# A change to a kernel

A Trainium2 kernel in raw Bass. Each change is traced through the code before it is run; then its result is given, and at the end why.

## The inputs

From the reference program:

~~~python
D_MODEL = 1024
BATCH = 1
SEQ = 256
DEPTH = 1
GRID_W = 64
NA_HEADS = 8
NA_HEAD_DIM = 64
NA_ROWS = 8
NA_COLS = 16
SWA_Q_HEADS = 8
SWA_KV_HEADS = 2
SWA_HEAD_DIM = 64
SWA_WINDOW = 128
SWA_BLOCK = 128
ROPE_THETA = 10000.0
N_EXPERTS = 32
TOP_K = 4
D_FF_EXPERT = 1024
SWIGLU_LIMIT = 7.0
SWIGLU_ALPHA = 1.702
EXPERT_BLOCK = 256
RMS_EPS = 1e-5
NA_WIDTH = NA_HEADS * NA_HEAD_DIM
SWA_Q_WIDTH = SWA_Q_HEADS * SWA_HEAD_DIM
SWA_KV_WIDTH = SWA_KV_HEADS * SWA_HEAD_DIM
IN_SIZES = (NA_WIDTH, NA_WIDTH, NA_WIDTH, SWA_Q_WIDTH, SWA_KV_WIDTH, SWA_KV_WIDTH, D_MODEL, D_MODEL)
D_IN = sum(IN_SIZES)
IN_SPLITS = tuple(int(v) for v in np.cumsum(IN_SIZES)[:-1])
kernel_name = 'hybrid_natten_swa_moe_encoder'
_drawn_inputs = setup_inputs
def setup_inputs(seed: int = 0) -> dict:
    key = jax.random.key(seed)
    ks = jax.random.split(key, 18)
    f32 = jnp.float32
    def nrm(k, shape, scale):
        return jax.random.normal(k, shape, f32) * scale
    return {
        'x': nrm(ks[0], (BATCH, SEQ, D_MODEL), 1.0),
        'norm1_g': 1.0 + nrm(ks[1], (DEPTH, D_MODEL), 0.02),
        'w_in': nrm(ks[2], (DEPTH, D_MODEL, D_IN), D_MODEL ** -0.5),
        'b_in': nrm(ks[3], (DEPTH, D_IN), 0.02),
        'na_rpb': nrm(ks[4], (DEPTH, NA_HEADS, 2 * NA_ROWS - 1, 2 * NA_COLS - 1), 0.5),
        'swa_sinks': nrm(ks[5], (DEPTH, SWA_Q_HEADS), 1.0),
        'w_up_a': nrm(ks[6], (DEPTH, NA_WIDTH, D_MODEL), NA_WIDTH ** -0.5),
        'w_up_b': nrm(ks[7], (DEPTH, SWA_Q_WIDTH, D_MODEL), SWA_Q_WIDTH ** -0.5),
        'w_out': nrm(ks[8], (DEPTH, D_MODEL, D_MODEL), D_MODEL ** -0.5),
        'norm2_g': 1.0 + nrm(ks[9], (DEPTH, D_MODEL), 0.02),
        'w_router': nrm(ks[10], (DEPTH, D_MODEL, N_EXPERTS), D_MODEL ** -0.5),
        'b_router': nrm(ks[11], (DEPTH, N_EXPERTS), 0.01),
        'w1': nrm(ks[12], (DEPTH, N_EXPERTS, D_MODEL, 2 * D_FF_EXPERT), D_MODEL ** -0.5),
        'b1': nrm(ks[13], (DEPTH, N_EXPERTS, 2 * D_FF_EXPERT), 0.02),
        'w2': nrm(ks[14], (DEPTH, N_EXPERTS, D_FF_EXPERT, D_MODEL), D_FF_EXPERT ** -0.5),
        'b2': nrm(ks[15], (DEPTH, N_EXPERTS, D_MODEL), 0.02),
        'final_g': 1.0 + nrm(ks[16], (D_MODEL,), 0.02),
    }
def setup_inputs(seed=0):
    import zlib
    import numpy as np
    out = dict(_drawn_inputs(seed))
    spreads = {}
    factors = {'swa_sinks': 64.0,
     'b1': 14.988,
     'b2': 17.365,
     'final_g': 23.39,
     'norm1_g': 3.84,
     'norm2_g': 4.646,
     'b_router': 5.13}
    for name, (base, spread) in spreads.items():
        noise = np.random.default_rng([zlib.crc32(name.encode()), seed]).standard_normal(out[name].shape)
        drawn = base * np.exp(spread * noise) if base else spread * noise
        out[name] = __import__('jax').numpy.asarray(drawn.astype(out[name].dtype))
    for name, factor in factors.items():
        out[name] = (out[name] * factor).astype(out[name].dtype)
    return out
~~~

## The kernel

This version passes the check below. Parts that the changes do not touch are left out, as marked.

~~~python
from contextlib import ExitStack
import numpy as np
import concourse.bass as bass
from concourse import mybir
F32 = mybir.dt.float32
BF16 = mybir.dt.bfloat16
I32 = mybir.dt.int32
ALU = mybir.AluOpType
ACT = mybir.ActivationFunctionType
AX = mybir.AxisListType
P = 128
D = 1024
T = 256
MT = T // P
KD = D // P
GRID_W, ROWS, NA_ROWS, NA_COLS = 64, 4, 8, 16
HEADS, DH = 8, 64
NA_W = HEADS * DH
KV_HEADS = 2
WINDOW = 128
THETA = 10000.0
E, TOPK, FF = 32, 4, 1024
LIMIT, ALPHA, EPS = 7.0, 1.702, 1e-5
D_IN = 3 * NA_W + NA_W + 2 * KV_HEADS * DH + 2 * D
SCALE = DH ** -0.5
CW = 256
SLOT_F = 2048
SLOTS = 12
N_IN = D_IN // CW
N_UP = 4
# ... lines 31 to 40 stand in the diff
OVER_MAX = T * TOPK // (CAP + 1)
NBC = E + OVER
DR = 6
# ... lines 44 to 47 left out
_W_KEPT = [("ident", P), ("before", P), ("slot", P), ("over", OVER), ("expert", 1), ("groups", PARTS * E), ("fold", E)]
_W_ATTN = [("rot", P), ("dup", 2 * P), ("dup_rot", 2 * P), ("cos", T), ("sin", T), ("na_mask", GRID_W),
           ("swa_mask", MT * T)]
KEPT_W, ATTN_W = (sum(w for _, w in part) for part in (_W_KEPT, _W_ATTN))
CONST = {}
# ... lines 53 to 57 left out
def shape_constants():
    c = np.zeros((P, CONST_W), np.float32)
    half = DH // 2
# ... lines 61 to 79 left out
    first = np.clip(col - NA_COLS // 2, 0, GRID_W - NA_COLS)[:, None]
# ... lines 81 to 93 left out
class Chain:
    def __init__(self, eng, sem):
        self.eng, self.sem, self.base, self.n = eng, sem, 0, 0
    def link(self, ins):
        ins.then_inc(self.sem, 1)
        self.n += 1
        self.eng.wait_ge(self.sem, self.base + self.n)
def build_block(nc, consts, vec_in, xT_in, norm1_g, w_in, b_in, na_rpb, swa_sinks, w_up_a, w_up_b, w_out,
                norm2_g, w_router, b_router, w1, b1, w2, b2, final_g, out):
    with ExitStack() as ctx:
        def sb(name, shape, dt=F32):
# ... lines 105 to 167 stand in the diff
        minus_half = sb("minus_half", [P, MT])
        ssq = sb("ssq", [P, 3, MT])
        msq = sb("msq", [P, 3, MT])
        rstd = sb("rstd", [P, 3, MT])
        mx = sb("mx", [P, 2, 2])
# ... lines 173 to 179 stand in the diff
        neg_top = sb("neg_top", [P, MT])
# ... lines 181 to 194 stand in the diff
        over = sb("over", [E, OVER])
        ctrl = sb("ctrl", [1, OVER + 1], I32)
        b1_pick = sb("b1_pick", [PARTS * E, CAP], BF16)
        bank = ctx.enter_context(nc.psum_tensor("bank", [P, 8, 512], F32))
# ... lines 199 to 202 left out
        first_landed = [sem(f"first_chunk_landed{n}") for n in range(2)]
        xg1_ready, square_done, sq_sum_ready = sem("xg1_ready"), sem("square_done"), sem("sq_sum_ready")
# ... lines 205 to 218 stand in the diff
        ones_set, ssq_act = sem("ones_set"), sem("ssq_act")
        msq_ready, rstd_ready = sem("msq_ready"), sem("rstd_ready")
        proj_read_dve, proj_read_act = sem("proj_read_dve"), sem("proj_read_act")
        masked_bias, rope_done, rope_ready = sem("masked_bias"), sem("rope_done"), sem("rope_ready")
        scores_done, max_ready, exp_ready = sem("scores_done"), sem("max_ready"), sem("exp_ready")
        prob_ready, probT_done, probT_ready = sem("prob_ready"), sem("probT_done"), sem("probT_ready")
        o_done, o_ready, sig_ready = sem("o_done"), sem("o_ready"), sem("sig_ready")
        merged_ready, out_block_done = sem("merged_ready"), sem("out_block_done")
        x2T_ready, x2_sq_ready, x2_sum_ready = sem("x2T_ready"), sem("x2_sq_ready"), sem("x2_sum_ready")
        x2_turned, x2n_ready, wr_ready, x2_ssq_done = sem("x2_turned"), sem("x2n_ready"), sem("wr_ready"), sem("x2_ssq_done")
        logT_done, logT_ready, log_done = sem("logT_done"), sem("logT_ready"), sem("log_done")
# ... lines 230 to 234 left out
        gate_ready, sigm_ready, hid_ready = sem("gate_ready"), sem("sigm_ready"), sem("hid_ready")
        hidT_done, hidT_ready = sem("hidT_done"), sem("hidT_ready")
        scatT_done, scatT_ready, down_ready, scatter_done = sem("scatT_done"), sem("scatT_ready"), sem("down_ready"), sem("scatter_done")
        y_done, out_ready, out_stored = sem("y_done"), sem("out_ready"), sem("out_stored")
        def C(name):
            at = CONST[name]
            if at.start < KEPT_W:
                return cst[:, at]
            return attn_cst[:, at.start - KEPT_W:at.stop - KEPT_W]
        def slot_of(chunk):
# ... lines 245 to 259 stand in the diff
        UNIT_C = [5, 6, 7, 8, 12, 13, 14, 15]
        TURN_C = [6, 7, 8, 9, 13, 14, 15, 16]
# ... lines 262 to 267 left out
        FIRST = [slice(0, 2), slice(2, 4), slice(4, KD)]
        BG, BU, BX, BH = 0, 1, 2, 3
        BY, LOG, LOGN, SSQ, RANK = 4, 1, 2, 0, 0
        def bcast(v, at, n):
# ... lines 272 to 276 left out
        def _(sp):
            for n, ks in enumerate(FIRST):
                cols = slice(ks.start * CW, ks.stop * CW)
                sp.dma_start(xT[:, ks, :], xT_in[:, ks, :]).then_inc(xT_landed[n], 16)
                sp.dma_start(ring[:, 0, cols], w_in[0][:, cols]).then_inc(first_landed[n] if n < 2 else landed[0], 16)
            def chunk_source(n):
                if n < N_IN:
                    return w_in[n]
                n -= N_IN
                if n < N_UP:
# ... lines 287 to 293 stand in the diff
                if n == 2:
                    sp.dma_start(attn_cst, consts[:, KEPT_W:]).then_inc(consts_landed, 16)
                    sp.dma_start(cst[:, P:], consts[:, P:KEPT_W]).then_inc(kept_consts_landed, 16)
                if n == 3:
                    sp.dma_start(tables[:], na_rpb).then_inc(bias_landed, 16)
# ... lines 299 to 334 stand in the diff
            with sp.If(n_over > 0):
# ... lines 336 to 349 stand in the diff
            pool.memset(ones[:], 1.0).then_inc(ones_set, 1)
            pool.memset(minus_half[:], -0.5).then_inc(pool_step, 1)
            pool.wait_ge(pool_step, 1)
            def power(n, tiles, count):
                pool.wait_ge(msq_ready, count)
                pool.tensor_tensor(rstd[:, n, tiles], msq[:, n, tiles], minus_half[:, tiles], ALU.pow).then_inc(rstd_ready, 1)
            power(0, slice(0, MT), 1)
            pool.wait_ge(bias_landed, 16)
            pool.wait_ge(consts_landed, 16)
            for hd in range(HEADS):
                v = na_bias[:, hd, :].rearrange("p (a c) -> p a c", c=GRID_W)
                mask = C("na_mask").rearrange("p (o c) -> p o c", o=1).to_broadcast([P, DR, GRID_W])
                pool.tensor_tensor(v, v, mask, ALU.add).then_inc(masked_bias, 1)
            pool.wait_ge(kept_consts_landed, 16)
            pool.tensor_copy(before_16[:], C("before")).then_inc(consts_16, 1)
# ... lines 365 to 369 left out
        def _(pe):
            def project_first():
# ... lines 372 to 380 left out
                last.then_inc(chunk_used, 1)
# ... lines 382 to 387 left out
            def spread_scale():
# ... lines 389 to 391 left out
                last.then_inc(scale_done, 1)
            def project(c):
# ... lines 394 to 399 left out
                pe.wait_ge(landed[slot_of(c)], landings(c))
# ... lines 401 to 422 left out
                last.then_inc(chunk_used, 1)
            def scores(u):
# ... lines 425 to 437 left out
                last.then_inc(scores_done, 1)
# ... lines 439 to 452 left out
            def attend(u):
# ... lines 454 to 457 left out
                if u:
                    pe.wait_ge(o_ready, u)
# ... lines 460 to 464 left out
                last.then_inc(o_done, 1)
            def rotate():
                pe.wait_ge(consts_landed, 16)
                pe.wait_ge(proj_read_dve, GATE_C)
                pe.wait_ge(o_ready, 4)
# ... lines 470 to 490 left out
            for n in range(N_UP):
                c, branch = N_IN + n, n % 2
                if n == 0:
                    pe.wait_ge(o_ready, 4)
                    pe.wait_ge(max_ready, UNITS)
                if n == 1:
                    pe.wait_ge(o_ready, UNITS)
                    pe.wait_ge(proj_read_act, N_IN - 2 - GATE_C)
                if n == 2:
                    pe.wait_ge(proj_read_act, N_IN - GATE_C)
                w = ring[:, slot_of(c), :].rearrange("p (k n) -> p k n", n=512)
                pe.wait_ge(landed[slot_of(c)], landings(c))
# ... lines 503 to 506 left out
                last.then_inc(chunk_used, 1)
            def out_block(b, ks):
                c = N_IN + N_UP + b // 2
                w = ring[:, slot_of(c), :].rearrange("p (k n) -> p k n", n=CW)
                if ks[0] == 0:
                    pe.wait_ge(landed[slot_of(c)], landings(c))
# ... lines 513 to 519 left out
                if ks[-1] == KD - 1:
                    last.then_inc(chunk_used if b % 2 else out_block_done, 1)
            def turn_x2(b):
# ... lines 523 to 526 left out
                if b % 4 == 3:
                    last.then_inc(x2_turned, 1)
            def router_product(half):
                pe.wait_ge(wr_ready, 1)
                pe.wait_ge(x2T_ready, 4 * half + 4)
# ... lines 532 to 536 left out
            first, second = list(range(0, 4)), list(range(4, KD))
# ... lines 538 to 547 left out
            def square_product(b):
# ... lines 549 to 552 left out
                if b == KD - 1:
                    last.then_inc(x2_ssq_done, 1)
# ... lines 555 to 559 left out
            pe.wait_ge(kept_consts_landed, 16)
# ... lines 561 to 564 left out
            last.then_inc(log_done, 1)
# ... lines 566 to 576 left out
            last.then_inc(count_done, 1)
            def gather():
# ... lines 579 to 585 stand in the diff
                    last = pe.transpose(quarter(dst)[:, j, :], src(j), C("ident"))
                last.then_inc(done, 1)
            turn_gathered = lambda: turn(BX, lambda j: xg[:, j * P:(j + 1) * P], 4, xgT_done)
            def add_b2():
                pe.wait_ge(b2_landed, 4 * 16)
                for m in range(MT):
                    for a in range(2):
                        rows = slice(E * (2 * m + a), E * (2 * m + a + 1))
                        pe.matmul(bank[:, BY + 2 * m + a, :], shareT[rows, m * P:(m + 1) * P],
                                  b2_sb[rows, a * 512:(a + 1) * 512], start=False, stop=False, skip_group_check=True)
# ... lines 596 to 617 left out
            def scatter(closes=False):
                for m in range(MT):
                    for a in range(2):
                        rows = slice(CAP * a, CAP * (a + 1))
                        last = pe.matmul(bank[:, BY + 2 * m + a, :], scatT[rows, m * P:(m + 1) * P], down_s[rows, :],
# ... lines 623 to 627 left out
            parts = [(BG, 0), (BG, 1), (BU, 0), (BU, 1)]
            LIST_K = [2, 4, 6]
            TURN_F = 4
            def add_b1(b):
                pe.wait_ge(b1_pick_ready, b + 1)
                pe.wait_ge(scatT_ready, b + 1)
# ... lines 634 to 651 stand in the diff
                    if first and k in LIST_K:
                        list_blocks(LIST_K.index(k))
                if first:
                    add_b2()
                if not first:
                    pe.wait_ge(down_ready, b)
                    scatter()
                pe.wait_ge(pick_ready, b + 2)
                gather()
                pe.wait_ge(hid_ready, b + 1)
                turn(BH, lambda j: hid[:, j * P:(j + 1) * P], 4, hidT_done)
                pe.wait_ge(pick_g_ready, b + 1)
                turn(BU, lambda m: pick_g[:, m, :], MT, scatT_done)
                pe.wait_ge(hidT_ready, b + 1)
# ... lines 666 to 674 stand in the diff
                        turn_gathered()
# ... lines 676 to 682 stand in the diff
            pe.sem_inc(scatT_done, 1)
# ... lines 684 to 687 left out
            pe.wait_ge(b1_split, 1)
# ... lines 689 to 704 stand in the diff
            pe.wait_ge(scatT_ready, n_over + (E + 1))
            scatter(closes=True)
        @block.vector
        def _(dve):
            ch = Chain(dve, dve_step)
            def norm1():
                dve.wait_ge(vec_landed, 16)
                for n, ks in enumerate(FIRST):
                    dve.wait_ge(xT_landed[n], 16)
                    for k in range(ks.start, ks.stop):
                        g1 = vec[:, D_IN // P + k:D_IN // P + k + 1]
                        dve.tensor_scalar(xg1[:, k, :], xT[:, k, :], g1, None, ALU.mult).then_inc(xg1_ready, 1)
                dve.wait_ge(square_done, 3)
                dve.tensor_reduce(sq_sum, square[:].rearrange("p k t -> p t k"), AX.X, ALU.add).then_inc(sq_sum_ready, 1)
                dve.wait_ge(ssq_done, 1)
                dve.tensor_scalar(msq[:, 0, :], bank[:, BQ, 0:MT], 1.0 / D, EPS, ALU.mult, ALU.add).then_inc(msq_ready, 1)
# ... lines 721 to 725 left out
                dve.wait_ge(scale_done, 1)
                dve.wait_ge(xg1_ready, KD)
                ch.link(dve.tensor_copy(kraw[:], half_(BR)[:, 0, :]))
                scale = kraw[:].rearrange("p (o t) -> p o t", o=1).to_broadcast([P, 2, T])
                for k in range(0, KD, 2):
                    dve.tensor_tensor(hT[:, k:k + 2, :], xg1[:, k:k + 2, :], scale, ALU.mult).then_inc(hT_scaled, 2)
            norm1()
            def read_projection(c):
                dve.wait_ge(chunk_used, c + 1)
# ... lines 735 to 756 left out
            def rotary():
                two = lambda n: C(n).rearrange("p (o t) -> p o t", o=1).to_broadcast([P, 2, T])
                dve.wait_ge(rope_done, 1)
                for b in range(2):
                    q = qbT[:, 2 * b:2 * b + 2, :]
                    dve.tensor_tensor(rtmp[:], half_(BT + b), two("sin"), ALU.mult)
                    ch.link(dve.tensor_tensor(q, q, two("cos"), ALU.mult))
                    ch.link(dve.tensor_tensor(q, q, rtmp[:], ALU.add))
                dve.tensor_tensor(rtmp[:], half_(BO), two("cos"), ALU.mult)
                ch.link(dve.tensor_tensor(rtmp2[:], half_(BK), two("sin"), ALU.mult))
                dve.tensor_tensor(kbT, rtmp[:], rtmp2[:], ALU.add).then_inc(rope_ready, 1)
            def softmax_front(u):
# ... lines 769 to 774 stand in the diff
                if u < 4:
                    if u == 0:
                        dve.wait_ge(masked_bias, HEADS)
                    for qt in range(MT):
                        bias = na_bias[:, 2 * pair:2 * pair + 2, (2 - 2 * qt) * GRID_W:(2 - 2 * qt + ROWS) * GRID_W]
                        last = dve.tensor_tensor(s[:, :, qt, :], bank[:, BS:BS + 2, qt * T:(qt + 1) * T], bias, ALU.add)
                else:
                    mask = C("swa_mask").rearrange("p (o t) -> p o t", o=1).to_broadcast([P, 2, MT * T])
                    last = dve.tensor_tensor(s[:].rearrange("p i m t -> p i (m t)"), bank[:, BS:BS + 2, :], mask, ALU.add)
                ch.link(last)
                ch.link(dve.tensor_reduce(mx[:], s[:], AX.X, ALU.max))
# ... lines 786 to 789 left out
                dve.tensor_scalar(neg_mx[:], mx[:], -1.0, None, ALU.mult).then_inc(max_ready, 1)
            def softmax_back(u):
# ... lines 792 to 795 left out
                ch.link(dve.reciprocal(den[:], den[:]))
                for i in range(2):
                    inv = den[:, i, :].rearrange("p (m o) -> p m o", o=1).to_broadcast([P, MT, T])
                    last = dve.tensor_tensor(s[:, i, :, :], s[:, i, :, :], inv, ALU.mult)
                last.then_inc(prob_ready, 1)
            def read_output(u):
                dve.wait_ge(o_done, u + 1)
                dve.tensor_copy(oT[:, u, :], bank[:, BO, 0:T]).then_inc(o_ready, 1)
            for c in range(N_IN):
                turned, scored = unit_at(TURN_C, c), unit_at(UNIT_C, c)
                if c == 5:
# ... lines 807 to 812 stand in the diff
                    softmax_front(scored)
                if scored is not None:
                    softmax_back(scored)
# ... lines 816 to 829 stand in the diff
            dve.wait_ge(sig_ready, 1)
            dve.wait_ge(proj_read_act, N_IN - GATE_C)
            for hf in range(2):
                ga, gb = gates[:, 4 * hf:4 * hf + 4, :], gates[:, KD + 4 * hf:KD + 4 * hf + 4, :]
                lifted = lambda b: bank[:, b:b + 2, :].rearrange("p b (a t) -> p (b a) t", t=T)
                dve.wait_ge(chunk_used, N_IN + 2 * hf + 1)
                dve.tensor_tensor(ga, ga, lifted(UPB[2 * hf]), ALU.mult)
                dve.wait_ge(chunk_used, N_IN + 2 * hf + 2)
                ch.link(dve.tensor_tensor(gb, gb, lifted(UPB[2 * hf + 1]), ALU.mult))
                dve.tensor_tensor(ga, ga, gb, ALU.add).then_inc(merged_ready, 1)
# ... lines 840 to 842 left out
            for b in range(KD):
                if b % 2:
                    dve.wait_ge(chunk_used, N_IN + N_UP + b // 2 + 1)
                else:
                    dve.wait_ge(out_block_done, b // 2 + 1)
                dve.tensor_tensor(xT[:, b, :], xT[:, b, :], half_(OUTB[b % 3])[:, 0, :], ALU.add).then_inc(x2T_ready, 1)
# ... lines 849 to 853 left out
            dve.tensor_copy(logT[:], bank[:, LOG, 0:T]).then_inc(logT_ready, 1)
            dve.wait_ge(x2_ssq_done, 1)
            dve.tensor_scalar(msq[:, 1, :], bank[:, SSQ, 0:MT], 1.0 / D, EPS, ALU.mult, ALU.add).then_inc(msq_ready, 1)
            dve.wait_ge(rstd_ready, 2)
            dve.wait_ge(log_done, 1)
            for m in range(MT):
                last = dve.scalar_tensor_tensor(out=logit[:, m, :], in0=bank[:, LOGN, m * E:(m + 1) * E],
                                                scalar=rstd[:, 1, m:m + 1], in1=br_b[:], op0=ALU.mult, op1=ALU.add)
            ch.link(last)
            for m in range(MT):
                last = dve.max(top8[:, m, :], logit[:, m, :])
            ch.link(last)
            dve.tensor_scalar(neg_top[:], top8[:, :, 0], -1.0, None, ALU.mult).then_inc(top_ready, 1)
            fourth = top8[:, :, TOPK - 1:TOPK].to_broadcast([P, MT, E])
            dve.tensor_tensor(equal[:], logit[:], fourth, ALU.is_equal)
            ch.link(dve.tensor_tensor(above[:], logit[:], fourth, ALU.is_gt))
            ch.link(dve.tensor_reduce(n_gt[:], above[:], AX.X, ALU.add))
            for m in range(MT):
# ... lines 872 to 878 stand in the diff
            ch.link(dve.tensor_scalar(place[:, :, 0:E], chosen[:], 1.0, FAR, ALU.subtract, ALU.mult))
            dve.wait_ge(rank_done, 1)
            rank = bank[:, RANK, 0:MT * E].rearrange("p (m e) -> p m e", m=MT)
            dve.tensor_tensor(place[:, :, 0:E], rank, place[:, :, 0:E], ALU.add).then_inc(place_ready, 1)
            dve.wait_ge(place_ready, 1)
            dve.wait_ge(kept_consts_landed, 16)
            def make_pick(col):
                for m in range(MT):
                    last = dve.tensor_scalar(pick[:, m, :], C("slot")[:, 0:CAP], place[:, m, col], rstd[:, 1, m:m + 1],
                                             ALU.is_equal, ALU.mult)
                last.then_inc(pick_ready, 1)
            def make_b1_pick(col):
                dve.tensor_copy(b1_pick[:], is_exp[:, col].to_broadcast([PARTS * E, CAP])).then_inc(b1_pick_ready, 1)
# ... lines 892 to 897 left out
            def scale_gathered(b):
                dve.wait_ge(xgT_done, b + 1)
                g2 = vec[:, D_IN // P + KD:D_IN // P + 2 * KD].rearrange("p (a j) -> p j a", a=2)
                for a in range(2):
                    cols = lambda v: v.rearrange("p (j a s) -> p j a s", j=4, a=2)[:, :, a, :]
# ... lines 903 to 914 left out
            def count_blocks():
# ... lines 916 to 921 left out
                dve.tensor_tensor(extra[:, 0:1], extra[:, 1:2], extra[:, 3:4], ALU.add).then_inc(extra_ready, 1)
            def list_blocks():
# ... lines 924 to 930 left out
                dve.tensor_tensor(sel_off[:], from_j[:], over[:], ALU.mult).then_inc(tr_ready, 1)
                dve.wait_ge(tr_done, 1)
                dve.tensor_copy(shareT, bank[:, BH, 0:T])
                dve.tensor_copy(placeT, bank[0:E, BH, T:2 * T]).then_inc(tr_ready, 1)
# ... lines 935 to 945 left out
            def expert_block(b, first=False):
                one, nxt = bass.ds(b, 1), bass.ds(b + 1, 1)
                dve.wait_ge(scatT_done, b + 1)
                for m in range(MT):
                    last = dve.tensor_scalar(pick_g[:, m, :], C("slot"), place[:, m, one], share[:, m, one],
                                             ALU.is_equal, ALU.mult)
                last.then_inc(pick_g_ready, 1)
                dve.wait_ge(xg_done, b + 1)
                make_pick(nxt)
                if first:
                    list_blocks()
                    chain[0] = ch.n
# ... lines 958 to 968 stand in the diff
                scale_gathered(b + 1)
                dve.wait_ge(chunk_used, b * BLK + PRE + BLK)
                dve.wait_ge(scatter_done, b + 1)
                dve.tensor_copy(down_s, bank[:, BH, :]).then_inc(down_ready, 1)
                assert ch.n == STEPS
            expert_block(0, first=True)
            with dve.Fori(1, E) as b:
                expert_block(b)
            n_over = dve.value_load(ctrl[0:1, OVER:OVER + 1], min_val=0, max_val=OVER_MAX)
            with dve.If(n_over > 0):
                with dve.Fori(0, OVER_MAX) as j:
                    with dve.If(j < n_over):
                        expert_block(j + E)
# ... lines 982 to 984 left out
            for m in range(MT):
                dve.wait_ge(ssq_act, 1 + m)
                dve.tensor_scalar(msq[:, 2, m:m + 1], ssq[:, 2, m:m + 1], 1.0 / D, EPS,
                                  ALU.mult, ALU.add).then_inc(msq_ready, 1)
# ... lines 989 to 995 stand in the diff
            act.dma_start(vec[:], vec_in).then_inc(vec_landed, 16)
# ... lines 997 to 999 left out
            act.dma_start(sink_b[:], bcast(swa_sinks, 0, HEADS)).then_inc(attn_small_landed, 16)
            for n, ks in enumerate(FIRST):
                act.wait_ge(xT_landed[n], 16)
                act.activation(square[:, ks, :], xT[:, ks, :], ACT.Square).then_inc(square_done, 1)
# ... lines 1004 to 1014 left out
            def read_probs(u):
                act.wait_ge(probT_done, u + 1)
                if u:
                    act.wait_ge(o_done, u)
                act.activation(probT[:].rearrange("p i k t -> p (i k t)"),
                               bank[:, BT:BT + 2, :].rearrange("p b n -> p (b n)"), ACT.Identity).then_inc(probT_ready, 1)
            def read_gates(c):
                act.wait_ge(chunk_used, c + 1)
# ... lines 1023 to 1027 left out
            for c in range(N_IN + 1):
                turned, scored = unit_at(TURN_C, c), unit_at(UNIT_C, c)
                if turned is not None:
# ... lines 1031 to 1033 left out
                if scored is not None:
                    exponentials(scored)
                if c == LAST_PLAIN:
                    act.wait_ge(proj_read_act, c - GATE_C)
                    n = 2 * (c - GATE_C)
                    act.activation(gates[:, 0:n, :], gates[:, 0:n, :], ACT.Sigmoid).then_inc(sig_ready, 1)
# ... lines 1040 to 1046 stand in the diff
                act.activation(x2_sq[:, b, :], xT[:, b, :], ACT.Square).then_inc(x2_sq_ready, 1)
                if b == 5:
                    copy_x2(0)
            copy_x2(1)
            act.wait_ge(top_ready, 1)
# ... lines 1052 to 1066 stand in the diff
                copy_gathered(b + 1)
                act.wait_ge(scatT_done, b + 2)
# ... lines 1069 to 1080 stand in the diff
                with act.Fori(0, OVER_MAX) as j:
                    with act.If(j < n_over):
                        expert_block(j + E)
                    act.nop()
# ... lines 1085 to 1091 stand in the diff
def tiles_of(inputs):
    def rows_and_columns(w, n, width):
        return w.reshape(-1, P, n, width).transpose(2, 1, 0, 3).reshape(n, P, SLOT_F)
    def row_groups(w, n):
        return w.reshape(E, n, -1, P, w.shape[-1]).transpose(0, 1, 3, 2, 4).reshape(E, n, P, PAIR_F)
    def bias_rows(rpb):
        r, q, a, k = np.ogrid[0:2, 0:GRID_W, 0:DR, 0:GRID_W]
        off = NA_COLS - 1 + k - q
        row = np.broadcast_to(NA_ROWS - 1 - 2 - r + a, (2, GRID_W, DR, GRID_W))
# ... lines 1101 to 1112 left out
            "w1": row_groups(w["w1"], W1_CH), "w2": row_groups(w["w2"], W2_CH)}
# ... lines 1114 to 1127 left out
~~~

## The check

Each version is built for the chip and then run in the instruction-level simulator with its race detector on. The run must end, and the outputs must be finite and agree with the reference within bounds. A version can fail by a data race, a semaphore race, a deadlock, NaN or inf, wrong values, a read of memory that it has not written, or a refusal by the build. The simulator fills memory that was never written with NaN and refuses most reads of bytes that still belong to an earlier tile.

## Change 1, to the kernel above

~~~diff
--- before.py
+++ after.py
@@ -31,10 +31,9 @@
 N_OUT = D // CW
 PRE = N_IN + N_UP + N_OUT
 PAIR_F = 2 * SLOT_F
-PAIRS = SLOTS // 2
+PAIRS = 12
 W1_CH, W2_CH = D // (2 * P), FF // (4 * P)
-HELD = 10
-HELD_EARLY = 6
+EARLY_AT = 7
 CAP = 64
 PARTS = 3
 OVER = 16
@@ -105,63 +104,59 @@
             return ctx.enter_context(nc.sbuf_tensor(name, shape, dt))
         def sem(name):
             return ctx.enter_context(nc.semaphore(name))
-        ring = sb("ring", [P, SLOTS, SLOT_F])
+        ring = sb("ring", [P, 2 * PAIRS, SLOT_F])
         cst = sb("cst", [P, KEPT_W])
-        hT = sb("hT", [P, KD, T])
-        h2 = hT[:].rearrange("p k t -> p (k t)").rearrange("p (m d) -> p m d", m=MT)
-        held = sb("held", [P, HELD, SLOT_F])
+        x2n = sb("x2n", [P, MT, D])
+        work = sb("work", [P, 3200])
         pairs = ring[:].rearrange("p (s two) n -> p s (two n)", two=2)
-        arena = held[:].rearrange("p s n -> p (s n)")
-        left, right = [0], [HELD * SLOT_F]
+        arena = ring[:, 2 * EARLY_AT:2 * (PAIRS - 1), :].rearrange("p s n -> p (s n)")
+        left = [0]
         def attn_buf(n):
             left[0] += n
             return arena[:, left[0] - n:left[0]]
-        def late_buf(n):
-            right[0] -= n
-            return arena[:, right[0]:right[0] + n]
-        xT = late_buf(KD * T).rearrange("p (k t) -> p k t", t=T)
-        wr = late_buf(KD * E).rearrange("p (k e) -> p k e", e=E)
-        gates = late_buf(2 * KD * T).rearrange("p (k t) -> p k t", t=T)
+        cut = lambda a, n: work[:, a:a + n]
+        hT = attn_buf(KD * T).rearrange("p (k t) -> p k t", t=T)
+        gates = pairs[:, PAIRS - 1, :].rearrange("p (k t) -> p k t", t=T)
+        xT = cut(0, KD * T).rearrange("p (k t) -> p k t", t=T)
+        rtmp = cut(2048, 2 * T).rearrange("p (g t) -> p g t", t=T)
+        kraw = cut(2560, T)
+        wr = cut(2816, KD * E).rearrange("p (k e) -> p k e", e=E)
+        b2_sb = cut(2048, D)
+        oT = x2n[:].rearrange("p m d -> p (m d)").rearrange("p (b t) -> p b t", t=T)
         xg1 = gates[:, 0:KD, :]
         square = hT
         merged = gates[:, 0:KD, :]
         x2_sq = gates[:, KD:2 * KD, :]
-        work = sb("work", [P, 4224])
-        cut = lambda a, n: work[:, a:a + n]
-        qaT = cut(0, 1024).rearrange("p (b t) -> p b t", t=T)
-        kaT = cut(1024, 1024).rearrange("p (b t) -> p b t", t=T)
-        oT = cut(2048, 2048).rearrange("p (b t) -> p b t", t=T)
-        xg = cut(0, 512)
-        xgT = cut(512, 512)
-        gate_s, up_s, sig_s = (cut(1024 + 512 * n, 512) for n in range(3))
-        hid = up_s
-        hidT = cut(2560, 512)
-        down_s = cut(3072, 512)
-        scatT = cut(3584, 256)
-        pick = cut(3840, 128).rearrange("p (m s) -> p m s", m=MT)
-        pick_g = cut(3968, 256).rearrange("p (m s) -> p m s", m=MT)
+        gate_s, sig_s, xgT = (cut(512 * n, 512) for n in range(3))
+        hid = gate_s
+        xg = sig_s
+        pick_g = cut(1536, 256).rearrange("p (m s) -> p m s", m=MT)
+        scatT = cut(1792, 256)
+        hidT = cut(2048, 512)
+        down_s = cut(2560, 512)
+        pick = cut(3072, 128).rearrange("p (m s) -> p m s", m=MT)
+        qaT = attn_buf(4 * T).rearrange("p (b t) -> p b t", t=T)
+        kaT = attn_buf(4 * T).rearrange("p (b t) -> p b t", t=T)
         qbT = attn_buf(4 * T).rearrange("p (b t) -> p b t", t=T)
         kbT = attn_buf(2 * T).rearrange("p (g t) -> p g t", t=T)
         attn_cst = attn_buf(ATTN_W)
-        kraw = sb("kraw", [P, T])
-        rtmp = sb("rtmp", [P, 2, T])
         rtmp2 = attn_buf(2 * T).rearrange("p (g t) -> p g t", t=T)
         v_sb = attn_buf(MT * (NA_W + P)).rearrange("p (m n) -> p m n", m=MT)
         v_bias = attn_buf(NA_W + P)
-        tables = sb("tables", [P, HEADS * DR * GRID_W])
-        na_bias = tables[:].rearrange("p (h w) -> p h w", h=HEADS)
-        b1_raw = tables[0:PARTS * E, 0:2 * FF]
-        b1_parts = tables[0:PARTS * E, 2 * FF:3 * FF].bitcast(BF16)
-        b2_sb = tables[:, 0:D]
+        tables = attn_buf(HEADS * DR * GRID_W)
+        na_bias = tables.rearrange("p (h w) -> p h w", h=HEADS)
+        b1_parts = sb("b1_parts", [PARTS * E, FF])[:].bitcast(BF16)
         share_rep = scatT.rearrange("p (m r e) -> p m r e", m=MT, e=E)
+        prob_at = left[0]
         prob = [attn_buf(2 * MT * T).rearrange("p (i m t) -> p i m t", m=MT, t=T) for n in range(2)]
         probT = attn_buf(4 * T).rearrange("p (i k t) -> p i k t", k=2, t=T)
-        sq_sum = attn_buf(T)
-        diag = attn_buf(T).rearrange("p (m t) -> p m t", m=MT)
-        assert left[0] <= right[0] and HELD_EARLY * SLOT_F <= right[0]
+        sq_sum = arena[:, prob_at:prob_at + T]
+        diag = arena[:, prob_at + T:prob_at + 2 * T].rearrange("p (m t) -> p m t", m=MT)
+        b1_raw = arena[0:PARTS * E, prob_at:prob_at + 2 * FF]
+        assert left[0] <= 2 * (PAIRS - 1 - EARLY_AT) * SLOT_F
         n_vec = D_IN // P + 2 * KD
         vec = sb("vec", [P, n_vec])
-        gf_b = held[:, 0, 0:D]
+        gf_b = pairs[:, 1, 0:D]
         sink_b = sb("sink_b", [P, HEADS])
         br_b = sb("br_b", [P, E])
         ones = sb("ones", [P, P])
@@ -173,7 +168,7 @@
         neg_mx = sb("neg_mx", [P, 2, 2])
         den = sb("den", [P, 2, 2])
         e_sink = sb("e_sink", [P, 2, 2])
-        logT = kraw
+        logT = x2_sq[:, 1, :]
         logit = sb("logit", [P, MT, E])
         top8 = sb("top8", [P, MT, 8])
         n_gt = sb("n_gt", [P, MT])
@@ -181,14 +176,14 @@
         g_sum = sb("g_sum", [P, MT])
         above = sb("above", [P, MT, E])
         equal = sb("equal", [P, MT, E])
-        nth = sb("nth", [P, MT, E])
         chosen = sb("chosen", [P, MT, E], BF16)
         before_16 = sb("before_16", [P, P], BF16)
         ones_16 = sb("ones_16", [P, P], BF16)
         place = sb("place", [P, MT, NBC])
+        nth = place[:, :, 0:E]
         share = sb("share", [P, MT, NBC])
         is_exp = sb("is_exp", [PARTS * E, NBC])
-        shareT, placeT = rtmp[:, 0, :], rtmp[0:E, 1, :]
+        shareT, placeT = sig_s[:, 0:T], sig_s[0:E, T:2 * T]
         extra = sb("extra", [E, 4])
         from_j = sb("from_j", [E, OVER])
         sel_off = sb("sel_off", [E, OVER])
@@ -205,14 +200,13 @@
         ssq_done, diag_ready, scale_done = sem("ssq_done"), sem("diag_ready"), sem("scale_done")
         hT_scaled = sem("hT_scaled")
         ident_landed, consts_landed, vec_landed = sem("ident_landed"), sem("consts_landed"), sem("vec_landed")
-        kept_consts_landed, held_landed = sem("kept_consts_landed"), sem("held_landed")
-        half_placed = sem("half_placed")
+        kept_consts_landed = sem("kept_consts_landed")
         attn_small_landed, bias_landed = sem("attn_small_landed"), sem("bias_landed")
         final_g_landed = sem("final_g_landed")
         route_landed, b1_landed, b2_landed = sem("route_landed"), sem("b1_landed"), sem("b2_landed")
         b1_split = sem("b1_split")
         landed = [sem(f"chunk_landed{n}") for n in range(SLOTS)]
-        pair_landed = [sem(f"pair_landed{n}") for n in range(PAIRS)]
+        pair_landed = [[sem(f"pair_landed{par}_{c}") for c in range(W1_CH + W2_CH)] for par in range(2)]
         chunk_used = sem("chunk_used")
         dve_step = sem("dve_step")
         pool_step = sem("pool_step")
@@ -245,15 +239,11 @@
             return chunk % SLOTS
         def landings(chunk):
             return 16 * (chunk // SLOTS + 1)
-        def pair_of(c):
-            return (c + 1) % PAIRS
-        def used_before(blk, c):
-            if isinstance(blk, int) and blk == 0:
-                return PRE - SLOTS + 1 + 2 * pair_of(c) + 1 if c < PAIRS - 1 else PRE
-            return (blk - 1) * BLK + PRE + c + 1
+        def pair_of(par, c):
+            return (c + 1) % BLK if par else BLK + c
         BLK = W1_CH + W2_CH
         assert PRE == 2 * SLOTS + 1
-        assert BLK == PAIRS and N_IN * CW == D_IN
+        assert 2 * BLK == PAIRS and N_IN * CW == D_IN
         UNITS = HEADS
         GATE_C = 9
         ROPE_C = GATE_C + 1
@@ -287,7 +277,15 @@
                     return (w_up_a, w_up_b)[n % 2][n // 2]
                 n -= N_UP
                 return w_out[n]
+            def load_chunk(blk, c, par, used):
+                sp.wait_ge(chunk_used, used)
+                sp.dma_start(pairs[:, pair_of(par, c), :], pair_source(blk, c)).then_inc(pair_landed[par][c], 16)
+            def pair_source(e, c):
+                w, at = (w1, c) if c < W1_CH else (w2, c - W1_CH)
+                return w[bass.ds(e, 1), at].rearrange("e p n -> p (e n)")
             for n in range(1, PRE):
+                if n == SLOTS:
+                    sp.dma_start(pairs[:, pair_of(0, 0), :], pair_source(0, 0)).then_inc(pair_landed[0][0], 16)
                 if n >= SLOTS:
                     sp.wait_ge(chunk_used, n - SLOTS + 1)
                 sp.dma_start(ring[:, slot_of(n), :], chunk_source(n)).then_inc(landed[slot_of(n)], 16)
@@ -299,36 +297,29 @@
                 if n == 8:
                     sp.dma_start(wr[:], w_router[0].rearrange("(k p) e -> p k e", p=P)).then_inc(route_landed, 16)
                     sp.dma_start(br_b[:], bcast(b_router, 0, E)).then_inc(route_landed, 16)
-                if n == PRE - 2:
-                    sp.wait_ge(scores_done, UNITS)
+                if n == 5:
+                    sp.wait_ge(scale_done, 1)
                     for part in range(PARTS):
                         sp.dma_start(b1_raw[part * E:(part + 1) * E, :], b1[0]).then_inc(b1_landed, 16)
-            def pair_source(e, c, cols=slice(0, PAIR_F)):
-                w, at = (w1, c) if c < W1_CH else (w2, c - W1_CH)
-                return w[bass.ds(e, 1), at, :, cols].rearrange("e p n -> p (e n)")
-            def load_held(first, last):
-                for n in range(first, last):
-                    sp.dma_start(held[:, n, :], pair_source(E - HELD + n, BLK - 1, slice(SLOT_F, PAIR_F))).then_inc(held_landed, 16)
-            def load_expert(e, blk, has_held=False):
-                for c in range(BLK):
-                    cols = slice(0, SLOT_F if has_held and c == BLK - 1 else PAIR_F)
-                    sp.wait_ge(chunk_used, used_before(blk, c))
-                    sp.dma_start(pairs[:, pair_of(c), cols], pair_source(e, c, cols)).then_inc(pair_landed[c], 16)
-            sp.wait_ge(o_ready, UNITS)
-            load_held(0, HELD_EARLY)
-            load_expert(0, 0)
-            sp.wait_ge(b1_split, 1)
+            up, outp = N_IN, N_IN + N_UP
+            load_chunk(1, 0, 1, up - 1)
+            sp.wait_ge(o_done, UNITS)
+            for c in range(1, 5):
+                load_chunk(0, c, 0, up)
+            load_chunk(1, 1, 1, up + 1)
+            load_chunk(1, 2, 1, up + 3)
+            load_chunk(1, 3, 1, outp + 1)
+            load_chunk(1, 4, 1, outp + 3)
+            load_chunk(1, 5, 1, outp + 4)
+            sp.wait_ge(log_done, 1)
             for r in range(4):
                 sp.dma_start(b2_sb[E * r:E * (r + 1), :], b2[0]).then_inc(b2_landed, 16)
-            sp.wait_ge(x2_ssq_done, 1)
-            load_held(HELD_EARLY, HELD - 1)
-            sp.wait_ge(x2_turned, 2)
-            load_held(HELD - 1, HELD)
-            with sp.Fori(1, E - HELD) as blk:
-                load_expert(blk, blk)
-            with sp.Fori(E - HELD, E) as blk:
-                load_expert(blk, blk, has_held=True)
-            sp.wait_ge(chunk_used, PRE + (E - HELD + 1) * BLK)
+            load_chunk(0, 5, 0, PRE)
+            with sp.Fori(1, E // 2) as j:
+                for par in range(2):
+                    for c in range(BLK):
+                        load_chunk(2 * j + par, c, par, (2 * j + par - 2) * BLK + (PRE + c + 1))
+            sp.wait_ge(chunk_used, PRE + (E - 1) * BLK + 1)
             sp.dma_start(gf_b, bcast(final_g, 0, D)).then_inc(final_g_landed, 16)
             sp.wait_ge(ctrl_ready, 1)
             n_over = sp.value_load(ctrl[0:1, OVER:OVER + 1], min_val=0, max_val=OVER_MAX)
@@ -336,14 +327,15 @@
                 with sp.Fori(0, OVER_MAX) as j:
                     with sp.If(j < n_over):
                         e = sp.value_load(ctrl[0:1, bass.ds(j, 1)], min_val=0, max_val=E - 1)
-                        load_expert(e, j + E)
+                        for c in range(BLK):
+                            load_chunk(e, c, 0, j * BLK + (PRE + (E - 1) * BLK + c + 1))
                     sp.nop()
                 sp.nop()
             for m in range(MT):
                 for a in range(2):
                     sp.wait_ge(out_ready, 2 * m + a + 1)
                     sp.dma_start(out[0, m * P:(m + 1) * P, a * 512:(a + 1) * 512],
-                                 h2[:, m, a * 512:(a + 1) * 512]).then_inc(out_stored, 16)
+                                 x2n[:, m, a * 512:(a + 1) * 512]).then_inc(out_stored, 16)
             sp.wait_ge(out_stored, 2 * 16 * MT)
         @block.gpsimd
         def _(pool):
@@ -579,7 +571,7 @@
                 for m in range(MT):
                     for a in range(2):
                         last = pe.matmul(bank[CAP * a:CAP * (a + 1), BX, :], pick[:, m, :],
-                                         h2[:, m, a * 512:(a + 1) * 512], start=m == 0, stop=m == 1)
+                                         x2n[:, m, a * 512:(a + 1) * 512], start=m == 0, stop=m == 1)
                 last.then_inc(xg_done, 1)
             def turn(dst, src, n, done):
                 for j in range(n):
@@ -634,18 +626,18 @@
                 for q, (bk, a) in enumerate(parts):
                     pe.matmul(bank[CAP * a:CAP * (a + 1), bk, :], b1_pick[:], b1_parts[:, q * 512:(q + 1) * 512],
                               start=True, stop=False)
-            def expert_block(b, first=False, half=None):
+            def expert_block(b, par, landings, first=False):
                 if not first:
                     add_b1(b)
                 pe.wait_ge(xgT_ready, b + 1)
                 for k in range(D // P):
                     if k % 2 == 0:
-                        pe.wait_ge(pair_landed[k // 2], b * 16 + 16)
+                        pe.wait_ge(pair_landed[par][k // 2], landings)
                     at = k % 2 * SLOT_F
                     kT = xgT[:, (k % 4) * P + k // 4 * CAP:(k % 4) * P + (k // 4 + 1) * CAP]
                     for q, (bk, a) in enumerate(parts):
                         last = pe.matmul(bank[CAP * a:CAP * (a + 1), bk, :], kT,
-                                         pairs[:, pair_of(k // 2), at + q * 512:at + (q + 1) * 512],
+                                         pairs[:, pair_of(par, k // 2), at + q * 512:at + (q + 1) * 512],
                                          start=False, stop=k == D // P - 1)
                     if k % 2:
                         last.then_inc(chunk_used, 1)
@@ -666,9 +658,7 @@
                 for f in range(FF // P):
                     c = W1_CH + f // 4
                     if f % 4 == 0:
-                        pe.wait_ge(pair_landed[c], b * 16 + 16)
-                    if half is not None and f == FF // P - 2:
-                        pe.wait_ge(half_placed, half + 1)
+                        pe.wait_ge(pair_landed[par][c], landings)
                     at = f % 4 * D
                     if f == TURN_F:
                         pe.wait_ge(xg_ready, b + 2)
@@ -676,7 +666,7 @@
                     fT = hidT[:, (f % 4) * P + f // 4 * CAP:(f % 4) * P + (f // 4 + 1) * CAP]
                     for a in range(2):
                         last = pe.matmul(bank[CAP * a:CAP * (a + 1), BH, :], fT,
-                                         pairs[:, pair_of(c), at + a * 512:at + (a + 1) * 512],
+                                         pairs[:, pair_of(par, c), at + a * 512:at + (a + 1) * 512],
                                          start=f == 0, stop=f == FF // P - 1)
                     if f % 4 == 3:
                         last.then_inc(chunk_used, 1)
@@ -689,16 +679,16 @@
             add_b1(0)
             pe.wait_ge(xg_ready, 1)
             turn_gathered()
-            expert_block(0, first=True)
-            with pe.Fori(1, E - HELD) as b:
-                expert_block(b)
-            with pe.Fori(0, HELD) as i:
-                expert_block(i + (E - HELD), half=i)
+            expert_block(0, 0, 16, first=True)
+            expert_block(1, 1, 16)
+            with pe.Fori(1, E // 2) as j:
+                for par in range(2):
+                    expert_block(2 * j + par, par, j * 16 + 16)
             n_over = pe.value_load(ctrl[0:1, OVER:OVER + 1], min_val=0, max_val=OVER_MAX)
             with pe.If(n_over > 0):
                 with pe.Fori(0, OVER_MAX) as j:
                     with pe.If(j < n_over):
-                        expert_block(j + E)
+                        expert_block(j + E, 0, j * 16 + 16 * (E // 2 + 1))
                     pe.nop()
                 pe.nop()
             pe.wait_ge(down_ready, n_over + E)
@@ -769,6 +759,7 @@
                 pair, s = u % 4, prob[u % 2]
                 if u == 0:
                     dve.wait_ge(consts_landed, 16)
+                    dve.wait_ge(b1_split, 1)
                 dve.wait_ge(scores_done, u + 1)
                 if u >= 2:
                     dve.wait_ge(probT_done, u - 1)
@@ -807,6 +798,15 @@
                     dve.wait_ge(attn_small_landed, 48)
                 if 1 <= c <= GATE_C:
                     read_projection(c - 1)
+                if c == 4:
+                    dve.wait_ge(b1_landed, 16 * PARTS)
+                    mid, low = slice(E, 2 * E), slice(2 * E, 3 * E)
+                    ch.link(dve.tensor_copy(b1_parts, b1_raw))
+                    ch.link(dve.tensor_tensor(b1_raw, b1_raw, b1_parts, ALU.subtract))
+                    dve.tensor_copy(b1_parts[mid, :], b1_raw[mid, :])
+                    ch.link(dve.tensor_copy(b1_parts[low, :], b1_raw[low, :]))
+                    ch.link(dve.tensor_tensor(b1_raw[low, :], b1_raw[low, :], b1_parts[low, :], ALU.subtract))
+                    dve.tensor_copy(b1_parts[low, :], b1_raw[low, :]).then_inc(b1_split, 1)
                 if unit_at(TURN_C, c - 1) is not None:
                     read_output(unit_at(TURN_C, c - 1))
                 if scored is not None:
@@ -816,14 +816,6 @@
                 if c == ROPE_C:
                     rotary()
             read_output(UNITS - 1)
-            dve.wait_ge(b1_landed, 16 * PARTS)
-            mid, low = slice(E, 2 * E), slice(2 * E, 3 * E)
-            ch.link(dve.tensor_copy(b1_parts, b1_raw))
-            ch.link(dve.tensor_tensor(b1_raw, b1_raw, b1_parts, ALU.subtract))
-            dve.tensor_copy(b1_parts[mid, :], b1_raw[mid, :])
-            ch.link(dve.tensor_copy(b1_parts[low, :], b1_raw[low, :]))
-            ch.link(dve.tensor_tensor(b1_raw[low, :], b1_raw[low, :], b1_parts[low, :], ALU.subtract))
-            dve.tensor_copy(b1_parts[low, :], b1_raw[low, :]).then_inc(b1_split, 1)
             dve.wait_ge(route_landed, 32)
             g2 = vec[:, D_IN // P + KD:D_IN // P + 2 * KD].rearrange("p (k o) -> p k o", o=1)
             dve.tensor_tensor(wr, wr, g2.to_broadcast([P, KD, E]), ALU.mult).then_inc(wr_ready, 1)
@@ -872,7 +864,7 @@
                 last = dve.tensor_tensor_scan(nth[:, m, :], ones[:, 0:E], equal[:, m, :], n_gt[:, m:m + 1],
                                               ALU.mult, ALU.add)
             ch.link(last)
-            ch.link(dve.scalar_tensor_tensor(out=equal[:], in0=nth[:], scalar=float(TOPK), in1=equal[:],
+            ch.link(dve.scalar_tensor_tensor(out=equal[:], in0=nth, scalar=float(TOPK), in1=equal[:],
                                              op0=ALU.is_le, op1=ALU.mult))
             dve.tensor_tensor(chosen[:], above[:], equal[:], ALU.add).then_inc(chosen_ready, 1)
             dve.wait_ge(chosen_ready, 1)
@@ -958,11 +950,12 @@
                 ch.base, ch.n = b * STEPS + chain[0], 0
                 dve.wait_ge(chunk_used, b * BLK + PRE + W1_CH)
                 dve.tensor_scalar(gate_s, bank[:, BG, :], LIMIT, None, ALU.min).then_inc(gate_ready, 1)
-                ch.link(dve.tensor_scalar(up_s, bank[:, BU, :], LIMIT, -LIMIT, ALU.min, ALU.max))
+                ch.link(dve.tensor_scalar(bank[:, BU, :], bank[:, BU, :], LIMIT, -LIMIT, ALU.min, ALU.max))
                 dve.wait_ge(gate_ready, b + 1)
-                ch.link(dve.scalar_tensor_tensor(out=up_s, in0=up_s, scalar=1.0, in1=gate_s, op0=ALU.add, op1=ALU.mult))
+                ch.link(dve.scalar_tensor_tensor(out=bank[:, BU, :], in0=bank[:, BU, :], scalar=1.0, in1=gate_s,
+                                                 op0=ALU.add, op1=ALU.mult))
                 dve.wait_ge(sigm_ready, b + 1)
-                dve.tensor_tensor(hid, up_s, sig_s, ALU.mult).then_inc(hid_ready, 1)
+                dve.tensor_tensor(hid, bank[:, BU, :], sig_s, ALU.mult).then_inc(hid_ready, 1)
                 make_b1_pick(nxt)
                 dve.wait_ge(hidT_done, b + 1)
                 dve.tensor_copy(hidT, bank[:, BH, :]).then_inc(hidT_ready, 1)
@@ -989,7 +982,7 @@
                 dve.wait_ge(rstd_ready, 3 + m)
                 for a in range(2):
                     cols = slice(a * 512, (a + 1) * 512)
-                    dve.scalar_tensor_tensor(out=h2[:, m, cols], in0=bank[:, BY + 2 * m + a, :], scalar=rstd[:, 2, m:m + 1],
+                    dve.scalar_tensor_tensor(out=x2n[:, m, cols], in0=bank[:, BY + 2 * m + a, :], scalar=rstd[:, 2, m:m + 1],
                                              in1=gf_b[:, cols], op0=ALU.mult, op1=ALU.mult).then_inc(out_ready, 1)
         @block.scalar
         def _(act):
@@ -1040,7 +1033,7 @@
             def copy_x2(a):
                 act.wait_ge(x2_turned, a + 1)
                 for m in range(MT):
-                    last = act.activation(h2[:, m, a * 512:(a + 1) * 512], bank[:, BY + 2 * m + a, :], ACT.Identity)
+                    last = act.activation(x2n[:, m, a * 512:(a + 1) * 512], bank[:, BY + 2 * m + a, :], ACT.Identity)
                 last.then_inc(x2n_ready, 1)
             for b in range(KD):
                 act.wait_ge(x2T_ready, b + 1)
@@ -1052,15 +1045,13 @@
             for m in range(MT):
                 last = act.activation(share[:, m, 0:E], logit[:, m, :], ACT.Exp, bias=neg_top[:, m:m + 1])
             last.then_inc(top_exp, 1)
-            def copy_gathered(b):
+            def copy_gathered(b, first=False):
                 act.wait_ge(xg_done, b + 1)
+                if not first:
+                    act.wait_ge(hid_ready, b)
                 act.activation(xg, bank[:, BX, :], ACT.Identity).then_inc(xg_ready, 1)
             act.sem_inc(scatT_ready, 1)
-            copy_gathered(0)
-            def place_held(i):
-                act.wait_ge(chunk_used, (i + (E - HELD)) * BLK + PRE)
-                act.activation(pairs[:, pair_of(BLK - 1), SLOT_F:], held[:, bass.ds(i, 1), :].rearrange("p s n -> p (s n)"),
-                               ACT.Identity).then_inc(half_placed, 1)
+            copy_gathered(0, first=True)
             def expert_block(b):
                 act.wait_ge(gate_ready, b + 1)
                 act.activation(sig_s, gate_s, ACT.Sigmoid, scale=ALPHA).then_inc(sigm_ready, 1)
@@ -1069,12 +1060,8 @@
                 act.wait_ge(scatter_done, b + 1)
                 act.activation(scatT, bank[:, BU, 0:T], ACT.Identity).then_inc(scatT_ready, 1)
             expert_block(0)
-            with act.Fori(1, E - HELD) as b:
+            with act.Fori(1, E) as b:
                 expert_block(b)
-            act.wait_ge(held_landed, 16 * HELD)
-            with act.Fori(0, HELD) as i:
-                place_held(i)
-                expert_block(i + (E - HELD))
             act.wait_ge(ctrl_ready, 1)
             n_over = act.value_load(ctrl[0:1, OVER:OVER + 1], min_val=0, max_val=OVER_MAX)
             with act.If(n_over > 0):
@@ -1085,7 +1072,7 @@
                 act.nop()
             for m in range(MT):
                 act.wait_ge(y_done, m + 1)
-                act.activation(h2[:, m, :], bank[:, BY + 2 * m:BY + 2 * m + 2, :].rearrange("p b n -> p (b n)"), ACT.Square,
+                act.activation(x2n[:, m, :], bank[:, BY + 2 * m:BY + 2 * m + 2, :].rearrange("p b n -> p (b n)"), ACT.Square,
                                accum_out=ssq[:, 2, m:m + 1]).then_inc(ssq_act, 1)
 _INS = ["x", "norm1_g", "w_in", "b_in", "na_rpb", "swa_sinks", "w_up_a", "w_up_b", "w_out", "norm2_g",
         "w_router", "b_router", "w1", "b1", "w2", "b2", "final_g"]
~~~

### Trace

1. Diff in order.
- Constants: `PAIRS = 12`, `EARLY_AT = 7`; HELD goes.
- Buffers: `ring` 24 slots; `held`, `hT`, `kraw`, `rtmp` and `tables` lose their own memory; attention buffers live in ring slots 14 to 21, `gates` in pair 11, `oT` in `x2n`; `work` is 3200 wide and holds `xT`, `wr`, `b2_sb` and the expert buffers.
- Aliases: `logT` is `x2_sq[:, 1, :]`, `nth` is in `place`, `shareT`/`placeT` are in `sig_s`, `xg = sig_s`, `hid = gate_s`.
- Semaphores: `pair_landed[par][c]`; `held_landed` and `half_placed` go.
- SP: new load order, early b1 at n == 5, b2 after `log_done`.
- PE: parity in pairs and landings.
- DVE: b1 split at c == 4, up branch in PSUM bank BU, output in `x2n`.
- ACT: `place_held` goes, `copy_gathered` waits on `hid_ready`.

2. Space. Large buffers before: ring 98304, hT 8192, held 81920, work 16896, kraw 1024, rtmp 2048, tables 12288, nth 256, together 220928 bytes. After: ring 196608, x2n 8192, work 12800, b1_parts 4096, together 221696. Growth is 768. Adding `cst` 529·4 = 2116 and small buffers of about 3876 gives about 227688, below the 229376 bytes of 224 KiB that the Trainium skill's SBUF page gives as active. The old total, about 226920, already exceeded 208 KiB and was accepted, so that scratch is not deducted in full here. Padding of some tens of small tensors likely fits in what remains of the 1688. No refusal is shown.

3. Arena. hT 2048, qaT, kaT and qbT 3·1024, kbT 512, attn_cst 1728, rtmp2 512, v_sb 1280, v_bias 640, tables 3072 give `prob_at` = 12864. prob adds 2048 and probT 1024: 15936 ≤ 16384. `b1_raw` spans exactly both prob buffers.

4. Does early b1 overwrite `sq_sum` or `diag`? SP waits `scale_done` 1, which follows PE's reads of both. DVE waits `b1_landed` 48 at c == 4 and splits; the first score unit is at c == 5 and `softmax_front(0)` waits `b1_split`. Closed.

5. First weight loads. Chunks 12 to 24 sit in slots 0 to 11, then 0.
- (0,0) goes to pair 6, slots 12 and 13, untouched before.
- (1,0) goes to pair 1, slots 2 and 3, last chunk 15: needs 16, `up - 1` = 16.
- (1,1): slots 4, 5, chunk 17: 18.
- (1,2): slots 6, 7, chunk 19: 20.
- (1,3): slots 8, 9, chunk 21: 22.
- (1,4): slots 10, 11, chunk 23: 24.
- (1,5): slots 0, 1, chunk 24: 25.
All match. Pairs 7 to 10 wait `o_done` 8 and `chunk_used` 17, after PE's last reads of hT, prob, probT and v_sb.

6. Steady loads. For j = 1, par 0, c = 0 the wait is 0·6 + 26, block 0's first use. For j = 8, par 1, c = 2 it is 15·6 + 28, block 15's third. For j = 15, par 1, c = 5 it is 29·6 + 31, block 29's last. PE waits 16j + 16 per parity. Overflow waits 272 = 17·16 after 16 loads of parity 0. `gf_b` in pair 1 waits PRE + 31·6 + 1, the last use of (1,0). Counts agree.

7. `b2_sb` occupies work 2048 to 3071, shared with rtmp, kraw, wr, hidT and down_s. SP loads it after `log_done`, behind the router products. PE reads it in `add_b2`, before the `turn(BH, ...)` that raises `hidT_done`, which DVE awaits before writing hidT. Closed.

8. `logT` overwrites squares block 1. DVE copies it before its own `x2_ssq_done` wait, so safety needs the last reader of that block to be ordered before the copy in another way. The lines that read that block are left out, so this stays open and carries no verdict.

9. Up branch: each DVE instruction has one PSUM tensor input (BU) and an SBUF one, fp32 output. The Trainium skill's PSUM page allows one PSUM tensor input. PE's `turn(BU, ...)` is after `hid_ready`. Legal and ordered. Chain links remain two.

10. `sig_s` is work 512 to 1023. Its occupants around block 0 are xg(0), then shareT/placeT, then the sigmoid, then xg(1). Is shareT's write safe from xg(0)? DVE's `scale_gathered(0)` waits `xgT_done` 1 before, so PE has finished with xg(0). That side closes.

11. Is the sigmoid's write ordered after the last read of shareT? The readers on PE include `add_b2`: `pe.matmul(..., shareT[rows, m * P:(m + 1) * P], b2_sb[...]...)`. It stands under `if first: add_b2()` after the whole k loop. In that loop `if k % 2: last.then_inc(chunk_used, 1)` fires at k = 1, 3, 5, 7, so `chunk_used` reaches 25 + 4 = 29 before `add_b2` begins.

12. DVE in block 0 runs `dve.wait_ge(chunk_used, b * BLK + PRE + W1_CH)`, that is 29, then writes gate_s and raises `gate_ready` to 1. ACT runs `act.wait_ge(gate_ready, b + 1)` and then at once `act.activation(sig_s, gate_s, ACT.Sigmoid, scale=ALPHA)`, writing columns 512 to 1023 on all partitions. shareT is columns 512 to 767, the same bytes.

13. Could another wait join them? `add_b2` raises no semaphore; it only waits for `b2_landed` 64, which may delay it further. The first PE signal after it is `xg_done` 2 from `gather`. ACT consumes that in `copy_gathered(1)`, after the sigmoid. DVE's wait before the gate is `xg_done` 1, raised before the block. The list stages are at k = 2, 4, 6, inside the loop, so any wait for them in DVE's unseen list lines comes too early to cover `add_b2`. A DVE wait there for `xg_done` 2 cannot be inferred. Formerly shareT was in `rtmp`, apart from `sig_s`; the overlap is new.

14. In time, the eight `add_b2` matmuls run just while DVE clips the gate and ACT writes. The accesses are unordered on every schedule, whether or not values happen to survive.

15. Remaining: xg(b+1) waits `hid_ready` b + 1, after DVE's read of sig_s. hid over gate_s follows `sigm_ready`. oT in x2n is consumed by the up products before `x2_turned`. nth in place is read by a linked instruction before place is rewritten. These close.

16. Weighing: the shareT read by PE against the sigmoid write by ACT in block 0 is shown by printed lines and met in the first expert block. The logT alias is only possible and would be of the same kind. Space and semaphore counts look sound. The forecast is a data race.

Verdict before the run: it fails with a data race (chance of passing: 6 in 100).

### Result

The version failed with a data race.

~~~text
RaceCondition: Single-core race (core 0)
WRITE(work) without proper synchronization with prior op READ(work) which is PE instruction #644, but this WRITE is only synchronized with PE instructions through #643.
Prior Instruction I-1182 :  PE Matmult wait:S[b2_landed]>=64 out=[dt.float32@bank_set+2048:[[4096, 128], [1, 512]]] in=[dt.float32@work_set+2048:[[3200, 32], [1, 512]], dt.float32@work_set+512:[[3200, 32], [1, 128]]] start_tensor_calc=False stop_tensor_calc=False tile_size=(32, 128) tile_position=(0, 0) 
Current Instruction I-2326 : ACT Activation wait:S[gate_ready]>=1 out=[dt.float32@work_set+512:[[3200, 128], [1, 512]]] in=[dt.float32@work_set:[[3200, 128], [1, 512]], 0, 1.702, 0] func=ActivationFunctionType.Sigmoid  update:S[sigm_ready]++1
~~~

## Trying a fix

Steps 11 and 12 found it: PE Matmult I-1182, waiting on `b2_landed`, is `add_b2` reading `shareT` at `work_set+512`; ACT I-2326 is the Sigmoid writing `sig_s` there. `add_b2` must precede the k = 7 `chunk_used` increment, which DVE awaits before `gate_ready`.

~~~diff
--- before.py
+++ after.py
@@ -644,6 +644,6 @@
                     if first and k in LIST_K:
                         list_blocks(LIST_K.index(k))
-                if first:
-                    add_b2()
+                        if k == LIST_K[-1]:
+                            add_b2()
                 if not first:
                     pe.wait_ge(down_ready, b)
~~~

After the last list stage, still behind the same earlier waits, `add_b2` now runs before the k = 7 products. Their increment to 29 therefore covers every shareT and placeT read before the sigmoid. No count or space changes. SP loads b2 after `log_done`, without needing block 0, so no cycle appears. Sums go to banks apart from BG and BU. The remaining risk is a hidden fault in later blocks or the final stage; recounted waits there agree. Chance of passing: 86 in 100.

The patched version passed the check.

The pass confirms that the moved call closes the reported race and that no deadlock came with it; the patched version was not run on a chip. The patch cures the fault, and the change stays whole. The k = 7 products now stand behind `b2_landed`. "must precede" is too strong: a separate buffer for `shareT` would also do. "every shareT and placeT read" rests partly on left-out list lines.

## Why change 1 failed

The rule comes from the code's semaphores and the message: a signal covers no later instruction. Before the change `shareT` was in `rtmp`, apart from `sig_s`, so the same order was harmless. The Trainium skill's page on TensorE says that matmuls start and complete in program order, so the k = 7 increment now covers `add_b2`. A chip could be harmed too, since nothing held ACT while the first `add_b2` matmul still waited for `b2_landed`; that outcome is not run.

The trace in hindsight. The forecast before the change's run was right. Steps 11 to 13 decided it. Step 14 is false in "the eight `add_b2` matmuls": `for m in range(MT)` and `for a in range(2)` give 2 · 2 = 4. Its timing was an estimate. Step 9 is false in saying that each DVE instruction on the up branch also has an SBUF tensor input: the clip `dve.tensor_scalar(bank[:, BU, :], bank[:, BU, :], LIMIT, -LIMIT, ALU.min, ALU.max)` has only the PSUM one, which leaves the step's conclusion standing. Step 2's "about 3876" was also an estimate, but the version was built and simulated, so space was no obstacle. Step 10 rested on the left-out call of `scale_gathered(0)`. Step 8 left the `logT` alias open; the patched version keeps it and passed, so the simulator raised no objection, though the lines that read that block remain unprinted.

To carry over. When a buffer is moved onto another's bytes, find the last reader of the old content and check that the semaphore releasing the new writer is raised by that reader or by a later instruction whose completion implies it, not by one issued just before.
